# A change to a kernel

A Trainium2 kernel in raw Bass. Each change is traced through the code before it is run; then its result is given, and at the end why.

## The inputs

From the reference program:

~~~python
D_MODEL = 1024
BATCH = 1
SEQ = 256
DEPTH = 2
N_MIXERS = 2
N_CONV = (DEPTH + 1) // 2
N_NSA = DEPTH // 2
CONV_WIDTH = 31
HEAD_DIM = 64
N_HEADS = D_MODEL // HEAD_DIM
N_KV = 4
GROUP = N_HEADS // N_KV
CMP_BLOCK = 32
CMP_STRIDE = 16
CMP_HIDDEN = 256
SLC_BLOCK = 64
N_SEL = 16
WINDOW = 512
Q_BLOCK = 32
ROPE_THETA = 10000.0
NSA_IN = N_HEADS * HEAD_DIM + 6 * N_KV * HEAD_DIM + 3 * N_HEADS
N_GROUPS = 4
EXPERTS_PER_GROUP = 8
N_EXPERTS = N_GROUPS * EXPERTS_PER_GROUP
EXPERT_TOPK = 2
D_EXPERT = 512
EXPERT_BLOCK = 256
PLE_DIM = 256
EPS = 1e-6
NEG = -1e30
kernel_name = "hybrid_conv_nsa_hmoe_ple"
_drawn_inputs = setup_inputs
def setup_inputs(seed: int = 0) -> dict:
    key = jax.random.key(seed)
    ks = iter(jax.random.split(key, 40))
    D, F = D_MODEL, D_EXPERT
    def nrm(shape, fan_in):
        return jax.random.normal(next(ks), shape, jnp.float32) * (fan_in ** -0.5)
    def gain(shape):
        return 1.0 + 0.02 * jax.random.normal(next(ks), shape, jnp.float32)
    def small(shape, s=0.02):
        return s * jax.random.normal(next(ks), shape, jnp.float32)
    x = jax.random.normal(next(ks), (BATCH, SEQ, D), jnp.float32)
    p = jax.random.normal(next(ks), (DEPTH, BATCH, SEQ, PLE_DIM), jnp.float32)
    offset = jax.random.randint(next(ks), (BATCH, 1), 0, 1024, dtype=jnp.int32)
    positions = (offset + jnp.arange(SEQ, dtype=jnp.int32)[None, :]).astype(jnp.int32)
    return {
        "x": x, "p": p, "positions": positions,
        "g_mix": gain((DEPTH, D)), "g_ffn": gain((DEPTH, D)), "g_ple": gain((DEPTH, D)),
        "conv_w_pw1": nrm((N_CONV, D, 2 * D), D), "conv_b_pw1": small((N_CONV, 2 * D)),
        "conv_w_dw": nrm((N_CONV, CONV_WIDTH, D), CONV_WIDTH), "conv_b_dw": small((N_CONV, D)),
        "conv_ln_g": gain((N_CONV, D)), "conv_ln_b": small((N_CONV, D)),
        "conv_w_pw2": nrm((N_CONV, D, D), D), "conv_b_pw2": small((N_CONV, D)),
        "nsa_w_in": nrm((N_NSA, D, NSA_IN), D),
        "nsa_q_norm": gain((N_NSA, HEAD_DIM)), "nsa_k_norm": gain((N_NSA, 3, HEAD_DIM)),
        "nsa_cmp_pe": small((N_NSA, 2, CMP_BLOCK, HEAD_DIM), 0.1),
        "nsa_cmp_w1": nrm((N_NSA, 2, CMP_BLOCK * HEAD_DIM, CMP_HIDDEN), CMP_BLOCK * HEAD_DIM),
        "nsa_cmp_w2": nrm((N_NSA, 2, CMP_HIDDEN, HEAD_DIM), CMP_HIDDEN),
        "nsa_w_out": nrm((N_NSA, N_HEADS * HEAD_DIM, D), N_HEADS * HEAD_DIM),
        "moe_w_rg": nrm((DEPTH, D, N_GROUPS), D), "moe_b_rg": small((DEPTH, N_GROUPS), 0.01),
        "moe_w_re": nrm((DEPTH, D, N_EXPERTS), D), "moe_b_re": small((DEPTH, N_EXPERTS), 0.01),
        "moe_w_gate": nrm((DEPTH, N_EXPERTS, D, F), D), "moe_w_up": nrm((DEPTH, N_EXPERTS, D, F), D),
        "moe_w_down": nrm((DEPTH, N_EXPERTS, F, D), F),
        "ple_w_proj": nrm((DEPTH, PLE_DIM, D), PLE_DIM), "ple_w_gate": nrm((DEPTH, D, D), D),
    }
def setup_inputs(seed=0):
    import zlib
    import numpy as np
    out = dict(_drawn_inputs(seed))
    spreads = {}
    factors = {'g_ple': 8.0, 'nsa_q_norm': 8.0, 'nsa_k_norm': 8.0, 'moe_b_rg': 2.769, 'moe_b_re': 4.107}
    for name, (base, spread) in spreads.items():
        noise = np.random.default_rng([zlib.crc32(name.encode()), seed]).standard_normal(out[name].shape)
        drawn = base * np.exp(spread * noise) if base else spread * noise
        out[name] = __import__('jax').numpy.asarray(drawn.astype(out[name].dtype))
    for name, factor in factors.items():
        out[name] = (out[name] * factor).astype(out[name].dtype)
    return out
~~~

## The kernel

This version passes the check below. Parts that the changes do not touch are left out, as marked.

~~~python
from contextlib import ExitStack
import numpy as np
import concourse.bass as bass
from concourse import mybir
ALU = mybir.AluOpType
ACT = mybir.ActivationFunctionType
F32 = mybir.dt.float32
I32 = mybir.dt.int32
AX = mybir.AxisListType
P = 128
DEPTH = 2
D = 1024
T = 256
NT = T // P
KD = D // P
TAPS = 31
HEADS, DH, NKV = 16, 64, 4
CMP_STRIDE, CMP_BLOCK, CMP_HID = 16, 32, 256
NC_ = T // CMP_STRIDE - 1
NG, NE, NEG_E = 4, 32, 8
# ... lines 21 to 23 left out
EPS = 1e-6
NEG = -1e30
BIGI = 1000.0
MAGIC = 12582912.0
# ... lines 28 to 35 stand in the diff
BGU, BGX, BHT, BY = 4, 5, 6, 7
H_DVE = [0, 4, 6, 10, 14, 16, 20]
H_ACT = [0, 0, 2, 2, 2, 4, 4]
RS_BEFORE = [0, 2, 4, 6, 9, 11]
ROW_MIX, ROW_FFN, ROW_PLE, ROW_BPW1, ROW_BDW, ROW_LNG, ROW_LNB, NROWS = 0, 16, 32, 48, 64, 72, 80, 88
def build(nc, x, p, positions, g_mix, g_ffn, g_ple, conv_w_pw1, conv_b_pw1, conv_w_dw, conv_b_dw,
# ... lines 42 to 44 left out
    with ExitStack() as ctx:
        def sb(name, shape, dt=F32):
            return ctx.enter_context(nc.sbuf_tensor(name, shape, dt))
        def sem(name):
            return ctx.enter_context(nc.semaphore(name))
        PS = ctx.enter_context(nc.psum_tensor("PS", [P, 8, 512], F32))
# ... lines 51 to 53 left out
        hn = sb("hn", [P, NT, D])
        xnT = sb("xnT", [P, KD, T])
        ppw = sb("ppw", [P, 4096])
        ident = sb("ident", [P, P])
        ones = sb("ones", [P, P])
        upper = sb("upper", [P, P])
        cmask = sb("cmask", [P, 2, P])
        vecT = sb("vecT", [P, NROWS])
        g8 = sb("g8", [P, 2, 8])
        wr = sb("wr", [P, DEPTH, KD, NG + NE])
        rowb = sb("rowb", [1, DEPTH * (NG + NE)])
        rstd = sb("rstd", [P, 2, NT])
        iot = sb("iot", [P, 32])
        ioti = sb("ioti", [P, 32], I32)
        iot256 = sb("iot256", [P, 32])
        iote = sb("iote", [P, 32])
        diot = sb("diot", [P, 32])
        thr = sb("thr", [P, 7])
# ... lines 72 to 85 stand in the diff
        eqr = carve(512).rearrange("p (a t) -> p a t", a=2)
        wT = [carve(256) for _ in range(2)]
# ... lines 88 to 121 left out
        off[0] = 0
# ... lines 123 to 149 left out
        mcol = carve(8)
        Pb2 = carve(1536)
        off[0] = 0
        sgm = [carve(256) for _ in range(2)]
# ... lines 154 to 164 stand in the diff
        wproj = ppw[:, 2048:4096].rearrange("p (c d) -> p c d", c=2)
        pin = ppw[:, 0:512].rearrange("p (t d) -> p t d", t=NT)
# ... lines 167 to 171 left out
        def dense(buf):
            return buf.rearrange("p (k n) -> p k n", k=KD)
        WB = [wb[:, i, :] for i in range(3)]
        R0 = [ring[:, 0, 4096 * i:4096 * (i + 1)] for i in range(3)]
        R1 = [ring[:, 1, 4096 * i:4096 * (i + 1)] for i in range(3)]
        PW1 = [WB[0], WB[1], WB[2], R1[0]]
        PW2 = [R1[1], R1[2]]
        w_last = WB[1].rearrange("p (k f) -> p k f", k=8)
        cv0 = ppw[:, 0:KD * (T + TAPS - 1)].rearrange("p (k q) -> p k q", k=KD)
        cT = hn[:, :, :].rearrange("p t (k q) -> p (t k) q", q=T)
        S = ring[:, 1, :]
# ... lines 183 to 190 left out
        Pc = ppw[:, 3072:4096].rearrange("p (t n e) -> p t n e", t=2, n=16)
        pT = S[:, 3072:6144].rearrange("p (b n) -> p b n", b=2)
        Pb = [x_.rearrange("p (i n) -> p i n", i=2) for x_ in (ppw[:, 0:1536], ppw[:, 1536:3072], Pb2)]
# ... lines 194 to 207 stand in the diff
        gu_in = [sem(f"gu_in{i}") for i in range(2)]
        last_in = sem("last_in")
        dn_in = [sem(f"dn_in{i}") for i in range(2)]
        out_st = sem("out_st")
        c_pool, c_dve, c_act = sem("c_pool"), sem("c_dve"), sem("c_act")
        const_ok = sem("const_ok")
        vtr, vec_ok = sem("vtr"), sem("vec_ok")
        h_dve, h_act = sem("h_dve"), sem("h_act")
        ssq_ok, var_ok, rs_ok, hn_dve, hn_act, tr_ok = sem("ssq_ok"), sem("var_ok"), sem("rs_ok"), sem("hn_dve"), sem("hn_act"), sem("tr_ok")
        xt_dve, xt_act = sem("xt_dve"), sem("xt_act")
        pw1_mm, sig_ok, glu_ok, conv_ok, lnmm, ln_c, ln_sq, ln_r, silu_ok, out_mm = [
            sem(s) for s in ("pw1_mm", "sig_ok", "glu_ok", "conv_ok", "lnmm", "ln_c", "ln_sq",
                             "ln_r", "silu_ok", "out_mm")]
        ptr, pT_ok, pp_mm, pp_ok = sem("ptr"), sem("pT_ok"), sem("pp_mm"), sem("pp_ok")
# ... lines 222 to 250 left out
        def _(sp):
            def cols(w, n):
                return w.rearrange("(k p) n -> p k n", p=P)[:, :, 512 * n:512 * (n + 1)]
            def gate_up_load(L, e, to, g, done):
                sp.dma_start(to, (moe_w_gate, moe_w_up)[g][L, e].rearrange("(p k) f -> p (k f)", k=8)).then_inc(done, 16)
# ... lines 256 to 265 left out
            def experts(L):
# ... lines 267 to 269 left out
                if L == 1:
                    expert(1, NE - 2, 0, NE + NE - 3)
                    sp.wait_ge(gu_mm, NE + NE - 2)
                    gate_up_load(1, NE - 1, R1[1], 1, gu_in[1])
# ... lines 274 to 290 stand in the diff
                    o = P * (c0 % 4)
                    sp.dma_start(dense(PW1[2 * (c0 // 4) + g])[:, :, o:o + P * (c1 - c0)], w).then_inc(pw1_in[i], 16)
            for n in range(2):
                sp.dma_start(dense(PW2[n]), cols(conv_w_pw2[0], n)).then_inc(w2_in[n], 16)
            expert(0, 0, 0)
            sp.wait_ge(pw1_mm, 4)
# ... lines 297 to 308 stand in the diff
            for n, b in ((3, 0), (4, 1), (0, 2)):
                if n == 0:
                    sp.wait_ge(y_mm, NE - 1)
                sp.dma_start(dense(R0[b]), cols(nsa_w_in[0], n)).then_inc(in_in[n], 16)
# ... lines 313 to 315 left out
            sp.dma_start(pei[0:16, :, :], nsa_cmp_pe[0].rearrange("s (j u) e -> j s (u e)", u=2)).then_inc(att_in, 16)
            for m, v in enumerate((nsa_q_norm[0:1, :], nsa_k_norm[0, 1:2, :], nsa_k_norm[0, 2:3, :], nsa_k_norm[0, 0:1, :])):
                sp.dma_start(gn[:, m, :], v.broadcast_to([P, DH])).then_inc(att_in, 16)
            sp.dma_start(invb, inv_freq.broadcast_to([P, DH // 2])).then_inc(att_in, 16)
            for s in range(2):
                sp.dma_start(w2c[:, s, :, :], nsa_cmp_w2[0, s].rearrange("(c p) n -> p c n", p=P)).then_inc(att_in, 16)
            sp.wait_ge(pl_mm, 3)
            sp.dma_start(dense(WB[0]), cols(nsa_w_in[0], 1)).then_inc(in_in[1], 16)
            sp.wait_ge(pl_mm, 4)
            sp.dma_start(WB[1].rearrange("p (j n) -> p j n", j=16),
                         nsa_cmp_w1[0, 0].rearrange("(j p) n -> p j n", p=P)).then_inc(w2_in[0], 16)
# ... lines 327 to 353 left out
        def _(pe):
            def norm_T(a, t):
                pe.wait_ge(hn_act if t else hn_dve, a + 1)
                for k in range(KD):
                    i = pe.transpose(PS[:, 4 + 2 * t + k // 4, (k % 4) * P:(k % 4 + 1) * P],
                                     hn[:, t, k * P:(k + 1) * P], ident[:, :])
                    if k % 4 == 3:
                        i.then_inc(tr_ok, 1)
            def xnT_ready(a, k, t):
                pe.wait_ge(xt_dve if k < 4 else xt_act, 2 * a + t + 1)
            def tokens_out(w, bank, t, done, a=None, lhs=xnT, start=True):
                for k in range(KD):
                    if a is not None:
                        xnT_ready(a, k, t)
                    i = pe.matmul(PS[:, bank, :], lhs[:, k, t * P:(t + 1) * P], w[:, k, :],
# ... lines 369 to 375 stand in the diff
                i.then_inc(ptr, 1)
# ... lines 377 to 384 stand in the diff
                i.then_inc(pp_mm, 1)
# ... lines 386 to 419 stand in the diff
                        xnT_ready(0, k, 1)
# ... lines 421 to 452 stand in the diff
                    for j in range(4):
                        i = pe.matmul(PS[32 * j:32 * j + 32, BGX, 0:Q4].rearrange("q (p c) -> q p c", c=2), lhs[:, t, :], rows[:, j],
# ... lines 455 to 480 left out
            def scatter(w):
# ... lines 482 to 484 left out
                                      ysb[32 * j:32 * j + 32, :], start=False, stop=False, skip_group_check=True)
# ... lines 486 to 497 stand in the diff
                        xnT_ready(a, k, t)
                        i = pe.matmul(o, xnT[:, k, t * P:(t + 1) * P], wr[:, L, k, :], start=False, stop=(k == KD - 1))
# ... lines 500 to 504 left out
                pe.wait_ge(const_ok, 2)
# ... lines 506 to 515 left out
                def rows(v, bk):
# ... lines 517 to 625 left out
            def q_products(t):
                for n in range(2):
                    pe.wait_ge(in_in[n], 16)
# ... lines 629 to 637 left out
            for s in range(2):
                i = pe.transpose(PS[:, 7, 16 * s:16 * s + 16], pei[0:16, s, :], ident[0:16, 0:16])
# ... lines 640 to 646 stand in the diff
                    i = pe.matmul(PS[0:60, s, 0:256], Bc[:, s, j, :, :].rearrange("p g n -> p (g n)"), w1[:, j, :], start=(j == 0), stop=(j == 15))
# ... lines 648 to 750 left out
            for hp in range(8):
                if hp < 5:
                    scores(hp + 3)
                pv(hp)
# ... lines 755 to 768 stand in the diff
            g = nc.gpsimd
            own = [0]
            def link(i):
                own[0] += 1
                i.then_inc(c_pool, 1)
                pool.wait_ge(c_pool, own[0])
# ... lines 775 to 784 left out
            link(g.iota(ioti[:, :], pattern=[[1, 32]], base=0, channel_multiplier=0))
# ... lines 786 to 792 stand in the diff
            def build_sel(c32, to, count, base, ok):
# ... lines 794 to 799 left out
            def build_wT(cc, to, count, base, ok):
                g.tensor_scalar(eqr, srow, cc, None, ALU.is_equal).then_inc(count, 1)
# ... lines 802 to 805 left out
            def moe(L):
                g0 = (NE + 1) * L
                pool.wait_ge(const_ok, 2)
# ... lines 809 to 852 left out
            link(g.tensor_scalar(iot256[:, :], iot[:, :], 256.0, None, ALU.add))
# ... lines 854 to 876 stand in the diff
            rsqrt(5, rstd[:, 1, 0:1])
# ... lines 878 to 880 left out
            pool.wait_ge(h_dve, H_DVE[3])
            link(g.memset(mka, 0.0))
            link(g.memset(mk1, 1.0))
            for t in range(NT):
# ... lines 885 to 891 stand in the diff
                for s in range(2):
# ... lines 893 to 900 left out
        def _(act):
            own = [0]
            def link(i):
                own[0] += 1
                i.then_inc(c_act, 1)
                act.wait_ge(c_act, own[0])
            def norm_half(a):
                if a == 0:
                    act.wait_ge(x_in, 16 * NT)
                else:
                    act.wait_ge(h_dve, H_DVE[a])
                    if H_ACT[a]:
                        act.wait_ge(h_act, H_ACT[a])
                nc.scalar.activation(hn[:, 1, :], h[:, 1, :], ACT.Square, accum_out=rstd[:, 0, 1:2]).then_inc(ssq_ok, 1)
                act.wait_ge(rs_ok, RS_BEFORE[a] + 2)
                nc.scalar.activation(hn[:, 1, :], h[:, 1, :], ACT.Copy, scale=rstd[:, 1, 1:2]).then_inc(hn_act, 1)
            def xnT_copy(a, row, t):
                act.wait_ge(tr_ok, 4 * a + 2 * t + 2)
                for k in range(4, KD):
# ... lines 920 to 945 stand in the diff
                if c >= 2:
                    act.wait_ge(glu_ok, c - 1)
                nc.scalar.activation(sgm[c % 2], PS[:, c % 4, T:2 * T], ACT.Sigmoid,
# ... lines 949 to 967 stand in the diff
                nc.scalar.copy(pT2, PS[:, 4, :].rearrange("p (c q) -> p c q", c=2)).then_inc(pT_ok, 1)
                def products(n):
# ... lines 970 to 976 stand in the diff
                nc.scalar.activation(sm[:, 4, :], sm[:, 3, :], ACT.Exp).then_inc(rt_e, 1)
                products(1)
# ... lines 979 to 984 left out
                nc.scalar.copy(xg, PS[:, BGX, 0:Q4]).then_inc(xg_ok, 1)
                act.wait_ge(rt_row, 3 * L + 1)
                nc.scalar.copy(wrow, PS[:, 7, :].rearrange("p (a q) -> p a q", a=2)).then_inc(row_act, 1)
# ... lines 988 to 1101 left out
            for hp in range(8):
                if hp >= 1:
                    heads_out(hp - 1)
                for b in (1, 2):
                    act.wait_ge(t_mm, 3 * hp + b + 1)
                    nc.scalar.copy(pT[:, hp % 2, 512 * b:512 * (b + 1)], PS[:, 4 + b, :]).then_inc(pt_act, 1)
# ... lines 1108 to 1112 left out
        def _(dve):
            v = nc.vector
            own = [0]
            def link(i):
                own[0] += 1
                i.then_inc(c_dve, 1)
                dve.wait_ge(c_dve, own[0])
            def bc(ap, dims):
                return ap.broadcast_to(dims)
            def square_sum(a):
# ... lines 1123 to 1129 stand in the diff
                v.tensor_scalar(rstd[:, 1, t:t + 1], rstd[:, 0, t:t + 1], 1.0 / D, EPS, ALU.mult, ALU.add).then_inc(var_ok, 1)
            def scale_half(a):
                dve.wait_ge(rs_ok, RS_BEFORE[a] + 1)
                v.tensor_scalar(hn[:, 0, :], h[:, 0, :], rstd[:, 1, 0:1], None, ALU.mult).then_inc(hn_dve, 1)
            def xnT_copy(a, row, t):
                dve.wait_ge(tr_ok, 4 * a + 2 * t + 1)
                v.tensor_tensor(xnT[:, 0:4, t * P:(t + 1) * P], PS[:, 4 + 2 * t, :].rearrange("p (k q) -> p k q", k=4),
                                bc(vecT[:, row:row + 4].unsqueeze(2), [P, 4, P]), ALU.mult).then_inc(xt_dve, 1)
            def norm(a, row):
                square_sum(a)
                dve.wait_ge(ssq_ok, a + 1)
# ... lines 1141 to 1205 stand in the diff
                link(v.tensor_reduce(mx_, vals, AX.X, ALU.max))
                link(v.tensor_tensor(onehot, vals, bc(mx_.unsqueeze(2), [P, 2, n]), ALU.is_equal))
                link(v.tensor_tensor(onehot, onehot, bc(diot[:, 0:n].unsqueeze(1), [P, 2, n]), ALU.mult))
# ... lines 1209 to 1217 left out
            def hT_copy():
# ... lines 1219 to 1225 stand in the diff
                lg, le = R[:, :, 0:NG], R[:, :, NG:NG + NE]
                first_of(lg, sm[:, 0, :], og, sm[:, 1, :], NG)
# ... lines 1228 to 1232 left out
                v.tensor_tensor(dg, lg, bc(sm[:, 0, :].unsqueeze(2), [P, 2, NG]), ALU.subtract).then_inc(rt_d, 1)
# ... lines 1234 to 1237 left out
                v.tensor_tensor(sm[:, 3, :], sm[:, 6, :], sm[:, 2, :], ALU.subtract).then_inc(rt_d, 1)
# ... lines 1239 to 1312 left out
                for t in range(NT):
                    for n in range(2):
# ... lines 1315 to 1319 left out
                        hs = h[:, t, 512 * n:512 * (n + 1)]
# ... lines 1321 to 1390 left out
            for i_, (t, lo, n) in enumerate(((0, 16, 8), (1, 16, 8), (0, 0, 16), (1, 0, 16))):
# ... lines 1392 to 1399 left out
                x_ = raw[:, t, lo:lo + n, :]
                link(v.tensor_tensor(x_, x_, bc(ssn[:, 24:24 + n].unsqueeze(2), [P, n, 64]), ALU.mult))
                for m, lo2, nn in (((0, 0, 16),) if lo == 0 else ((1, 16, 4), (2, 20, 4))):
                    x_ = raw[:, t, lo2:lo2 + nn, :]
# ... lines 1404 to 1467 left out
            def factors(hp):
# ... lines 1469 to 1481 left out
                for i_ in range(2):
                    for t in range(2 - i_):
                        for s in range(2):
                            n = 4 * i_ + 2 * t + s
                            x_ = Pb[hp % 3][:, i_, 256 * t + 128 * (t + 1) * s:256 * t + 128 * (t + 1) * (s + 1)]
                            i = v.tensor_scalar(x_, x_, fac[:, hp % 2, n:n + 1], None, ALU.mult)
# ... lines 1488 to 1494 stand in the diff
            i.then_inc(sc_d, 1)
# ... lines 1496 to 1498 left out
            v.tensor_tensor(pc3, pc3, bc(cst[:, 0, :].unsqueeze(2), [P, 32, NC_]), ALU.subtract).then_inc(sc_d, 1)
# ... lines 1500 to 1508 left out
            v.tensor_tensor(Pc[:, :, :, 0:NC_], Pc[:, :, :, 0:NC_], bc(mk1.unsqueeze(2), [P, 2, 16, NC_]), ALU.mult).then_inc(sc_p, 1)
            dve.wait_ge(sct_mm, 1)
            v.tensor_copy(PcT[:, 2:4, :], PS[:, 5, :].rearrange("p (k q) -> p k q", k=2)).then_inc(pct_ok, 1)
            for hp in range(8):
# ... lines 1513 to 1516 left out
                    dve.wait_ge(o_mm, hp - 1)
# ... lines 1518 to 1528 stand in the diff
        'nsa_cmp_pe', 'nsa_cmp_w1', 'nsa_cmp_w2', 'nsa_w_out', 'moe_w_rg', 'moe_b_rg', 'moe_w_re', 'moe_b_re',
        'moe_w_gate', 'moe_w_up', 'moe_w_down', 'ple_w_proj', 'ple_w_gate']
# ... lines 1531 to 1546 left out
~~~

## The check

Each version is built for the chip and then run in the instruction-level simulator with its race detector on. The run must end, and the outputs must be finite and agree with the reference within bounds. A version can fail by a data race, a semaphore race, a deadlock, NaN or inf, wrong values, a read of memory that it has not written, or a refusal by the build. The simulator fills memory that was never written with NaN and refuses most reads of bytes that still belong to an earlier tile.

## Change 1, to the kernel above

~~~diff
--- before.py
+++ after.py
@@ -28,8 +28,11 @@
 TWO_PI = (6.28125, 1.9350051879882812e-3, 3.0199159819567e-7)
 PI_LO = 3.1415925
 PW1_PARTS = ((0, 1), (1, 2), (2, 4), (4, 8))
-PE_TAPS, POOL_TAPS = 6, 5
-N_VEC, N_MISC, N_ATT = 9, 8 + 6, 8
+PE_TAPS, STACK = 16, 4
+RUNS = PE_TAPS // STACK
+DVE_TAPS = TAPS - PE_TAPS
+XW = T + STACK * (RUNS - 1)
+N_VEC, N_MISC, N_ATT = 7, 8 + 6, 8
 SCALE = DH ** -0.5
 ROPE_THETA = 10000.0
 ACC = 0
@@ -72,14 +75,15 @@
         extc = sb("extc", [P, 1])
         nhalf = sb("nhalf", [P, 1])
         colp = sb("colp", [P, 1])
+        stk = sb("stk", [P, 32])
         xtot = sb("xtot", [P, 1])
         tab = sb("tab", [P, 2, NE], I32)
-        A = sb("arena", [P, 4424])
+        A = sb("arena", [P, 4400])
         off = [0]
         def carve(n):
             a = off[0]
             off[0] += n
-            assert off[0] <= 4424, off[0]
+            assert off[0] <= 4400, off[0]
             return A[:, a:a + n]
         srow = carve(512).rearrange("p (a t) -> p a t", a=2)
         wrow = carve(512).rearrange("p (a t) -> p a t", a=2)
@@ -154,11 +158,13 @@
         prow = carve(512)
         mu, var = prow[:, 0:256], prow[:, 256:512]
         wdw = carve(8 * TAPS).rearrange("p (c w) -> p c w", c=8)
-        accb = [carve(256) for _ in range(2)]
-        dgb = carve(2 * PE_TAPS * P).rearrange("p (b i q) -> p b i q", b=2, i=PE_TAPS)
-        pac = [ppw[:, 2304:2560], ppw[:, 2560:2816]]
-        ptm = ppw[:, 2816:3072]
-        bpw2 = carve(1024)[0:1, :]
+        accb = carve(256)
+        wst = carve(8 * 4 * RUNS).rearrange("p (q c m) -> p q c m", q=4, c=8)
+        xst = [x_.rearrange("p (q u) -> p q u", q=4) for x_ in (ppw[:, 2304:2304 + 4 * XW], carve(4 * XW))]
+        dgb = [x_.rearrange("p (q m s) -> p q m s", q=4, m=RUNS) for x_ in (ppw[:, 3392:3392 + 512], carve(512))]
+        npv = carve(256)
+        sqb = [carve(256) for _ in range(2)]
+        bpw2 = xnT[0:1, 4:8, :].rearrange("p k q -> p (k q)")
         wdw_rows = ppw[0:TAPS, 3072:4096]
         posi = sb("posi", [P, 4], I32)
         pp = ppw[:, 0:2048].rearrange("p (t d) -> p t d", t=NT)
@@ -194,14 +200,14 @@
         PcT = S[:, 6144:7168].rearrange("p (c q) -> p c q", c=4)
         qT = hn[:, :, :].rearrange("p t (k q) -> p (t k) q", q=T)
         kT = xnT[:, :, :].rearrange("p (s g) q -> p s g q", s=2)
-        x_in, vec_in, misc_in, p_in = sem("x_in"), sem("vec_in"), sem("misc_in"), sem("p_in")
+        x_in, vec_in, misc_in, emb_in = sem("x_in"), sem("vec_in"), sem("misc_in"), sem("emb_in")
         g8_in = sem("g8_in")
         pw1_in = [sem(f"pw1_in{i}") for i in range(4)]
         w2_in = [sem(f"w2_in{i}") for i in range(2)]
         ple_in = [sem(f"ple_in{i}") for i in range(2)]
-        proj_in = sem("proj_in")
-        att_in, gate_in, mask_ok = sem("att_in"), sem("gate_in"), sem("mask_ok")
-        tap_mm, dg_ok, ptap_ok, root_in, root_ok = sem("tap_mm"), sem("dg_ok"), sem("ptap_ok"), sem("root_in"), sem("root_ok")
+        att_in, gate_in = sem("att_in"), sem("gate_in")
+        tap_mm, dg_ok, wdw_in, root_in, root_ok = sem("tap_mm"), sem("dg_ok"), sem("wdw_in"), sem("root_in"), sem("root_ok")
+        xst_act, xst_dve = sem("xst_act"), sem("xst_dve")
         x_bld = sem("x_bld")
         pe_step, pool_step = sem("pe_step"), sem("pool_step")
         in_in = [sem(f"in_in{i}") for i in range(5)]
@@ -274,17 +280,10 @@
                     sp.wait_ge(y_mm, NE + NE - 2)
                     down_load(1, NE - 1, R1[2], dn_in[1])
             def embeddings(L):
-                sp.dma_start(pin, p[L, 0].rearrange("(t q) d -> q t d", q=P)).then_inc(p_in, 16)
-                sp.dma_start(wproj, ple_w_proj[L].rearrange("(c p) d -> p c d", p=P)).then_inc(proj_in, 16)
+                sp.dma_start(pin, p[L, 0].rearrange("(t q) d -> q t d", q=P)).then_inc(emb_in, 16)
+                sp.dma_start(wproj, ple_w_proj[L].rearrange("(c p) d -> p c d", p=P)).then_inc(emb_in, 16)
             for t in range(NT):
                 sp.dma_start(h[:, t, :], x[0, t * P:(t + 1) * P, :]).then_inc(x_in, 16)
-            for r, v in ((ROW_MIX, g_mix), (ROW_FFN, g_ffn), (ROW_PLE, g_ple), (ROW_BPW1, conv_b_pw1),
-                         (ROW_BDW, conv_b_dw), (ROW_LNG, conv_ln_g), (ROW_LNB, conv_ln_b)):
-                rows = v.shape[0] * v.shape[1] // P
-                sp.dma_start(prow[r:r + rows, 0:P], v.rearrange("l (r c) -> (l r) c", c=P)).then_inc(vec_in, 16)
-            sp.dma_start(g8[:, :, :], g_ffn.rearrange("l (p k) -> p l k", k=8)).then_inc(g8_in, 16)
-            sp.dma_start(wdw_rows, conv_w_dw[0]).then_inc(vec_in, 16)
-            sp.dma_start(bpw2, conv_b_pw2).then_inc(vec_in, 16)
             for i, (c0, c1) in enumerate(PW1_PARTS):
                 for g in range(2):
                     w = conv_w_pw1[0].rearrange("(k p) n -> p k n", p=P)[:, :, D * g + P * c0:D * g + P * c1]
@@ -297,12 +296,14 @@
             for n in range(2):
                 sp.dma_start(dense(WB[n]), cols(ple_w_gate[0], n)).then_inc(ple_in[n], 16)
             sp.wait_ge(pw1_mm, 8)
+            sp.dma_start(bpw2, conv_b_pw2).then_inc(w2_in[0], 16)
+            gate_up_load(0, 1, R1[0], 0, gu_in[1])
             sp.dma_start(dense(WB[2]), cols(nsa_w_in[0], 2)).then_inc(in_in[2], 16)
-            gate_up_load(0, 1, R1[0], 0, gu_in[1])
             sp.wait_ge(conv_ok, KD)
             embeddings(0)
+            sp.wait_ge(out_mm, 3)
+            gate_up_load(0, 1, R1[1], 1, gu_in[1])
             sp.wait_ge(out_mm, 4)
-            gate_up_load(0, 1, R1[1], 1, gu_in[1])
             down_load(0, 1, R1[2], dn_in[1])
             experts(0)
             sp.wait_ge(gu_mm, NE - 1)
@@ -369,7 +370,7 @@
                                   start=start and k == 0, stop=(k == KD - 1))
                 i.then_inc(done, 1)
             def embeddings_T(L):
-                pe.wait_ge(p_in, 16 * (L + 1))
+                pe.wait_ge(emb_in, 32 * (L + 1))
                 for c in range(2):
                     for t in range(NT):
                         i = pe.transpose(PS[:, 4, (2 * c + t) * P:(2 * c + t + 1) * P], pin[:, t, c * P:(c + 1) * P], ident[:, :])
@@ -377,8 +378,7 @@
             def embedding_product(L, n, t):
                 if (n, t) == (0, 0):
                     pe.wait_ge(pT_ok, L + 1)
-                    pe.wait_ge(proj_in, 16 * (L + 1))
-                    pe.wait_ge(h_dve, H_DVE[3 * L + 1] - 2)
+                    pe.wait_ge(h_dve, H_DVE[3 * L + 1])
                 for c in range(2):
                     i = pe.matmul(PS[:, 2 * n + t, :], pT2[:, c, t * P:(t + 1) * P],
                                   wproj[:, c, 512 * n:512 * (n + 1)], start=(c == 0), stop=(c == 1))
@@ -386,34 +386,45 @@
             pe.wait_ge(const_ok, 1)
             pe.wait_ge(vec_in, 16 * N_VEC)
             pe.transpose(PS[:, 0, 0:NROWS], prow[0:NROWS, 0:P], ident[0:NROWS, 0:NROWS]).then_inc(vtr, 1)
+            norm_T(0, 0)
+            norm_T(0, 1)
+            pe.wait_ge(wdw_in, 16)
             for c in range(KD):
                 i = pe.transpose(PS[:, 2, c * TAPS:(c + 1) * TAPS], wdw_rows[:, c * P:(c + 1) * P],
                                  ident[0:TAPS, 0:TAPS])
             i.then_inc(vtr, 1)
-            norm_T(0, 0)
-            norm_T(0, 1)
             def taps(c):
-                pe.wait_ge(glu_ok, c + 1)
                 pe.wait_ge(dg_ok, c + 1)
                 if c >= 2:
                     pe.wait_ge(conv_ok, c - 1)
-                for i_ in range(PE_TAPS):
-                    w = TAPS - PE_TAPS + i_
-                    i = pe.matmul(PS[:, 4 + c % 2, 0:T], dgb[:, c % 2, i_, :], cv0[:, c, w:w + T],
-                                  start=(i_ == 0), stop=(i_ == PE_TAPS - 1))
+                pe.wait_ge(xst_act, c + 1)
+                pe.wait_ge(xst_dve, c + 1)
+                for m in range(RUNS):
+                    for q in range(4):
+                        i = pe.matmul(PS[32 * q:32 * q + 32, 4 + c % 2, 0:T], dgb[c % 2][:, q, m, :],
+                                      xst[c % 2][:, q, STACK * m:STACK * m + T], start=(m == 0), stop=(m == RUNS - 1))
                 i.then_inc(tap_mm, 1)
-            def channel_sum(c):
-                pe.wait_ge(conv_ok, c + 1)
+            def pivot_sum():
+                pe.wait_ge(conv_ok, 1)
+                pe.matmul(PS[:, 6, T:2 * T], ones[:, :], cT[:, 0, :], start=True, stop=True).then_inc(lnmm, 1)
+            def channel_sums(c):
+                if c < 2:
+                    pe.wait_ge(ln_c, c + 1)
+                else:
+                    pe.wait_ge(conv_ok, c + 1)
                 i = pe.matmul(PS[:, 6, 0:T], ones[:, :], cT[:, c, :], start=(c == 0), stop=(c == KD - 1))
                 if c == KD - 1:
                     i.then_inc(lnmm, 1)
+                pe.wait_ge(ln_sq, c + 1)
+                i = pe.matmul(PS[:, 7, 0:T], ones[:, :], sqb[c % 2], start=(c == 0), stop=(c == KD - 1))
+                i.then_inc(lnmm, 1)
             for c in range(KD):
                 part = (0, 1, 2, 2, 3, 3, 3, 3)[c]
                 pe.wait_ge(pw1_in[part], 32)
                 if c >= 4:
                     pe.wait_ge(glu_ok, c - 3)
-                else:
-                    pe.wait_ge(vec_ok, 2)
+                elif c >= 1:
+                    pe.wait_ge(vec_ok, 3)
                 for g in range(2):
                     w = dense(PW1[2 * (c // 4) + g])
                     for k in range(KD):
@@ -421,32 +432,33 @@
                         i = pe.matmul(PS[:, c % 4, g * T:(g + 1) * T], w[:, k, (c % 4) * P:(c % 4 + 1) * P],
                                       xnT[:, k, :], start=(k == 0), stop=(k == KD - 1))
                 i.then_inc(pw1_mm, 1)
+                if c == 2:
+                    pivot_sum()
                 if c >= 1:
                     taps(c - 1)
                 if c >= 3:
-                    channel_sum(c - 3)
-            taps(KD - 1)
+                    channel_sums(c - 3)
+            channel_sums(KD - 3)
+            pe.wait_ge(w2_in[0], 32)
             for n in range(2):
                 for t in range(NT):
                     pe.matmul(PS[:, 2 * n + t, :], ones[0:1, :], bpw2[:, 512 * n:512 * (n + 1)], start=True, stop=False)
-            for c in range(KD - 3, KD):
-                channel_sum(c)
-            for c in range(KD):
-                pe.wait_ge(ln_sq, c + 1)
-                i = pe.matmul(PS[:, 7, 0:T], ones[:, :], xnT[:, c, :], start=(c == 0), stop=(c == KD - 1))
-            i.then_inc(lnmm, 1)
-            for n in range(2):
-                pe.wait_ge(w2_in[n], 16)
-                for t in range(NT):
-                    if (n, t) == (1, 1):
+            taps(KD - 1)
+            for c in range(KD - 2, KD):
+                channel_sums(c)
+            pe.wait_ge(w2_in[1], 16)
+            for t in range(NT):
+                for n in range(2):
+                    if (t, n) == (1, 0):
                         embeddings_T(0)
+                    if (t, n) == (1, 1):
+                        pe.wait_ge(pT_ok, 1)
+                        norm_T(1, 0)
                     for k in range(KD):
-                        pe.wait_ge(silu_ok, k + 1)
-                        i = pe.matmul(PS[:, 2 * n + t, :], cT[:, k, t * P:(t + 1) * P], dense(PW2[n])[:, k, :],
+                        pe.wait_ge(silu_ok, KD * t + k + 1)
+                        i = pe.matmul(PS[:, 2 * n + t, :], xnT[:, k, t * P:(t + 1) * P], dense(PW2[n])[:, k, :],
                                       start=False, stop=(k == KD - 1))
                     i.then_inc(out_mm, 1)
-            embedding_product(0, 0, 0)
-            embedding_product(0, 0, 1)
             def gather(lhs):
                 for t in range(NT):
                     rows = hn[:, t, :].rearrange("q (p j c) -> q j p c", j=4, c=2)
@@ -486,12 +498,14 @@
                 return i
             def moe(L):
                 a = 3 * L + 1
-                norm_T(a, 0)
-                norm_T(a, 1)
                 pe.wait_ge(misc_in, 16 * N_MISC)
                 xnT_ready(a, 4, 0)
                 xnT_ready(a, 0, 0)
                 for t in range(NT):
+                    if t == 1:
+                        embedding_product(L, 0, 0)
+                        embedding_product(L, 0, 1)
+                        norm_T(a, 1)
                     o = PS[:, BGU, 64 * t:64 * t + 36]
                     pe.matmul(o, ones[0:1, :], rowb[0:1, 36 * L:36 * (L + 1)], start=True, stop=False)
                     for k in range(KD):
@@ -640,7 +654,7 @@
             i.then_inc(xpt_mm, 1)
             q_products(1)
             for s in range(2):
-                pe.wait_ge(w2_in[s], 32)
+                pe.wait_ge(w2_in[s], 48 - 16 * s)
                 pe.wait_ge(B_ok, s + 1)
                 w1 = (WB[1] if s == 0 else WB[2]).rearrange("p (j n) -> p j n", j=16)
                 for j in range(16):
@@ -755,14 +769,15 @@
                 if hp < 7:
                     probs_T(hp + 1)
             pe.wait_ge(o_ok, 8)
-            for n in range(2):
-                pe.wait_ge(in_in[n], 32)
-                for t in range(NT):
-                    if (n, t) == (1, 1):
+            for t in range(NT):
+                for n in range(2):
+                    pe.wait_ge(in_in[n], 32)
+                    if (t, n) == (1, 0):
                         embeddings_T(1)
+                    if (t, n) == (1, 1):
+                        pe.wait_ge(pT_ok, 2)
+                        norm_T(4, 0)
                     tokens_out(dense(WB[n]), 2 * n + t, t, out_mm, lhs=OT)
-            embedding_product(1, 0, 0)
-            embedding_product(1, 0, 1)
             moe(1)
         @block.gpsimd
         def _(pool):
@@ -786,7 +801,8 @@
             link(g.tensor_copy(iot[:, :], ioti[:, :]))
             for q in range(4):
                 link(g.iota(ioti[32 * q:32 * q + 32, 0:1], pattern=[[0, 1]], base=0, channel_multiplier=1))
-            g.tensor_copy(colp[:, :], ioti[:, 0:1]).then_inc(const_ok, 1)
+            link(g.tensor_copy(colp[:, :], ioti[:, 0:1]))
+            g.memset(mcol[:, 6:7], 0.0).then_inc(const_ok, 1)
             def rsqrt(n, x):
                 pool.wait_ge(var_ok, n)
                 g.tensor_tensor(x, x, nhalf[0:x.shape[0], 0:1].broadcast_to(list(x.shape)), ALU.pow).then_inc(rs_ok, 1)
@@ -854,23 +870,14 @@
             link(g.tensor_scalar(iote[:, :], iot[:, :], 256.0, None, ALU.mult))
             link(g.tensor_scalar(diot[:, :], iot[:, :], -1.0, float(NE), ALU.mult, ALU.add))
             g.tensor_scalar(thr[:, :], iot[:, 1:8], float(SLOTS), None, ALU.mult).then_inc(const_ok, 1)
+            link(g.tensor_scalar(stk[:, :], iot[:, :], colp[:, 0:1], None, ALU.is_equal))
+            pool.wait_ge(vec_ok, 3)
             for c in range(KD):
-                pool.wait_ge(glu_ok, c + 1)
                 if c >= 2:
-                    pool.wait_ge(conv_ok, c - 1)
-                for i_ in range(POOL_TAPS):
-                    w = TAPS - PE_TAPS - POOL_TAPS + i_
-                    u = cv0[:, c, w:w + T]
-                    if i_ == 0:
-                        g.tensor_scalar(pac[c % 2], u, wdw[:, c, w:w + 1], None, ALU.mult).then_inc(c_pool, 1)
-                        own[0] += 1
-                    else:
-                        link(g.tensor_scalar(ptm, u, wdw[:, c, w:w + 1], None, ALU.mult))
-                        i = g.tensor_tensor(pac[c % 2], pac[c % 2], ptm, ALU.add)
-                        if i_ < POOL_TAPS - 1:
-                            link(i)
-                i.then_inc(ptap_ok, 1)
-                pool.wait_ge(ptap_ok, c + 1)
+                    pool.wait_ge(tap_mm, c - 1)
+                shape = [P, 4, RUNS, 32]
+                g.tensor_tensor(dgb[c % 2], stk[:, :].unsqueeze(1).unsqueeze(1).broadcast_to(shape),
+                                wst[:, :, c, :].unsqueeze(3).broadcast_to(shape), ALU.mult).then_inc(dg_ok, 1)
             rsqrt(3, rstd[:, 1, 0:1])
             rsqrt(4, rstd[:, 1, 1:2])
             moe(0)
@@ -885,7 +892,7 @@
                 for m, f in ((mka, NEG), (mk1, 0.0)):
                     link(g.affine_select(out=m[:, t, :], in_=m[:, t, :], compare_op=ALU.is_ge, fill=f,
                                          base=t * P - (CMP_BLOCK - 1), pattern=[[-CMP_STRIDE, NC_]], channel_multiplier=1))
-            g.memset(mcol[:, 2:3], 0.0).then_inc(mask_ok, 1)
+            g.memset(mcol[:, 2:3], 0.0).then_inc(const_ok, 1)
             rsqrt(9, mcol[0:60, 1:2])
             for hp in range(8):
                 pool.wait_ge(s_fac, hp + 1)
@@ -920,26 +927,41 @@
                     i = nc.scalar.activation(xnT[:, k, t * P:(t + 1) * P], PS[:, 5 + 2 * t, (k - 4) * P:(k - 3) * P], ACT.Copy,
                                              scale=vecT[:, row + k:row + k + 1])
                 i.then_inc(xt_act, 1)
-            def norm(a, row, then=None):
+            def norm(a, row):
                 norm_half(a)
                 if a == 0:
-                    act.wait_ge(vec_ok, 2)
+                    act.wait_ge(vec_ok, 1)
                 for t in range(NT):
                     xnT_copy(a, row, t)
-                if then is not None:
-                    then()
             def fill2(dst, src):
                 act.dma_start(dst, src, allow_slow_non_contiguous=True).then_inc(misc_in, 16)
-            for L in range(DEPTH):
-                fill2(wr[:, L, :, 0:NG], moe_w_rg[L].rearrange("(k p) n -> p k n", p=P))
-                fill2(wr[:, L, :, NG:], moe_w_re[L].rearrange("(k p) n -> p k n", p=P))
-                fill2(rowb[0:1, 36 * L:36 * L + NG], moe_b_rg[L:L + 1, :])
-                fill2(rowb[0:1, 36 * L + NG:36 * (L + 1)], moe_b_re[L:L + 1, :])
-            for t in range(NT):
-                fill2(posi[:, t:t + 1], positions[0:1, t * P:(t + 1) * P].rearrange("o q -> q o"))
-            for g in range(NKV):
-                fill2(posi[NC_ * g:NC_ * (g + 1), 2:3],
-                      positions[0:1, CMP_BLOCK - 1:T:CMP_STRIDE].rearrange("o q -> q o"))
+            def small_loads(c):
+                if c in (2, 3):
+                    L = c - 2
+                    fill2(wr[:, L, :, 0:NG], moe_w_rg[L].rearrange("(k p) n -> p k n", p=P))
+                    fill2(wr[:, L, :, NG:], moe_w_re[L].rearrange("(k p) n -> p k n", p=P))
+                    fill2(rowb[0:1, 36 * L:36 * L + NG], moe_b_rg[L:L + 1, :])
+                    fill2(rowb[0:1, 36 * L + NG:36 * (L + 1)], moe_b_re[L:L + 1, :])
+                elif c == 4:
+                    for t in range(NT):
+                        fill2(posi[:, t:t + 1], positions[0:1, t * P:(t + 1) * P].rearrange("o q -> q o"))
+                elif c == 5:
+                    for g in range(NKV):
+                        fill2(posi[NC_ * g:NC_ * (g + 1), 2:3],
+                              positions[0:1, CMP_BLOCK - 1:T:CMP_STRIDE].rearrange("o q -> q o"))
+            def squares(c):
+                if c < 2:
+                    act.wait_ge(ln_c, c + 1)
+                else:
+                    act.wait_ge(conv_ok, c + 1)
+                    act.wait_ge(lnmm, c)
+                nc.scalar.activation(sqb[c % 2], cT[:, c, :], ACT.Square).then_inc(ln_sq, 1)
+            for r, v in ((ROW_MIX, g_mix), (ROW_FFN, g_ffn), (ROW_PLE, g_ple), (ROW_BPW1, conv_b_pw1),
+                         (ROW_BDW, conv_b_dw), (ROW_LNG, conv_ln_g), (ROW_LNB, conv_ln_b)):
+                rows = v.shape[0] * v.shape[1] // P
+                act.dma_start(prow[r:r + rows, 0:P], v.rearrange("l (r c) -> (l r) c", c=P)).then_inc(vec_in, 16)
+            act.dma_start(wdw_rows, conv_w_dw[0]).then_inc(wdw_in, 16)
+            act.dma_start(g8[:, :, :], g_ffn.rearrange("l (p k) -> p l k", k=8)).then_inc(g8_in, 16)
             norm(0, ROW_MIX)
             for c in range(KD):
                 act.wait_ge(pw1_mm, c + 1)
@@ -949,19 +971,25 @@
                                      bias=vecT[:, ROW_BPW1 + 8 + c:ROW_BPW1 + 9 + c]).then_inc(sig_ok, 1)
                 if c >= 2:
                     act.wait_ge(tap_mm, c - 1)
-                for i_ in range(PE_TAPS):
-                    w = TAPS - PE_TAPS + i_
-                    i = nc.scalar.activation(dgb[:, c % 2, i_, :], ident[:, :], ACT.Copy, scale=wdw[:, c, w:w + 1])
-                i.then_inc(dg_ok, 1)
-            for c in range(KD):
-                act.wait_ge(ln_c, c + 1)
-                nc.scalar.activation(xnT[:, c, :], cT[:, c, :], ACT.Square).then_inc(ln_sq, 1)
+                act.wait_ge(glu_ok, c + 1)
+                for j in range(STACK - 1):
+                    for q in range(4):
+                        i = nc.scalar.copy(xst[c % 2][32 * j:32 * j + 32, q, :],
+                                           cv0[32 * q:32 * q + 32, c, DVE_TAPS + j:DVE_TAPS + j + XW])
+                i.then_inc(xst_act, 1)
+                if c >= 2:
+                    squares(c - 2)
+                small_loads(c)
+            for c in range(KD - 2, KD):
+                squares(c)
             act.wait_ge(root_in, 1)
             nc.scalar.activation(var, var, ACT.Sqrt).then_inc(root_ok, 1)
-            for c in range(KD):
-                act.wait_ge(ln_r, c + 1)
-                nc.scalar.activation(cT[:, c, :], cT[:, c, :], ACT.Silu, scale=vecT[:, ROW_LNG + c:ROW_LNG + c + 1],
-                                     bias=vecT[:, ROW_LNB + c:ROW_LNB + c + 1]).then_inc(silu_ok, 1)
+            for t in range(NT):
+                for c in range(KD):
+                    act.wait_ge(ln_r, KD * t + c + 1)
+                    q = slice(t * P, (t + 1) * P)
+                    nc.scalar.activation(xnT[:, c, q], cT[:, c, q], ACT.Silu, scale=vecT[:, ROW_LNG + c:ROW_LNG + c + 1],
+                                         bias=vecT[:, ROW_LNB + c:ROW_LNB + c + 1]).then_inc(silu_ok, 1)
             def moe(L):
                 a = 3 * L + 1
                 act.wait_ge(ptr, L + 1)
@@ -970,7 +998,10 @@
                     for t in range(NT):
                         act.wait_ge(pp_mm, 4 * L + 2 * n + t + 1)
                         nc.scalar.copy(pp[:, t, 512 * n:512 * (n + 1)], PS[:, 2 * n + t, :]).then_inc(pp_ok, 1)
-                norm(a, ROW_FFN + 8 * L, lambda: products(0))
+                xnT_copy(a, ROW_FFN + 8 * L, 0)
+                norm_half(a)
+                xnT_copy(a, ROW_FFN + 8 * L, 1)
+                products(0)
                 act.wait_ge(rt_d, 2 * L + 1)
                 nc.scalar.activation(eg, dg, ACT.Exp).then_inc(rt_e, 1)
                 act.wait_ge(rt_d, 2 * L + 2)
@@ -1123,7 +1154,7 @@
                 if a > 0 and H_ACT[a]:
                     dve.wait_ge(h_act, H_ACT[a])
                 if a > 0:
-                    dve.wait_ge(h_dve, H_DVE[a] - (2 if a == 3 else 0))
+                    dve.wait_ge(h_dve, H_DVE[a] - (2 if a in (1, 3, 4) else 0))
                 link(v.tensor_tensor_reduce(hn[:, 0, :], h[:, 0, :], h[:, 0, :], 1.0, 0.0, ALU.mult, ALU.add, rstd[:, 0, 0:1]))
                 mean_square(0)
             def mean_square(t):
@@ -1141,65 +1172,96 @@
                 mean_square(1)
                 scale_half(a)
                 if a == 0:
-                    first_columns()
+                    dve.wait_ge(vtr, 1)
+                    v.tensor_copy(vecT[:, :], PS[:, 0, 0:NROWS]).then_inc(vec_ok, 1)
+                    dve.wait_ge(vec_ok, 1)
                 for t in range(NT):
                     xnT_copy(a, row, t)
             def first_columns():
-                dve.wait_ge(vtr, 1)
-                v.tensor_copy(vecT[:, :], PS[:, 0, 0:NROWS]).then_inc(vec_ok, 1)
                 dve.wait_ge(vtr, 2)
-                v.tensor_copy(wdw, PS[:, 2, 0:8 * TAPS].rearrange("p (c w) -> p c w", c=8)).then_inc(vec_ok, 1)
-                dve.wait_ge(vec_ok, 2)
+                taps = PS[:, 2, 0:8 * TAPS].rearrange("p (c w) -> p c w", c=8)
+                link(v.tensor_copy(wdw, taps))
+                for j in range(STACK):
+                    for q in range(4):
+                        i = v.tensor_copy(wst[32 * j:32 * j + 32, q, :, :],
+                                          taps[32 * q:32 * q + 32, :, DVE_TAPS + j::STACK])
+                i.then_inc(vec_ok, 2)
+                dve.wait_ge(vec_ok, 3)
                 link(v.memset(cv0[:, :, 0:TAPS - 1], 0.0))
             dve.wait_ge(x_in, 16 * NT)
             norm(0, ROW_MIX)
+            first_columns()
             def glu(c):
                 dve.wait_ge(sig_ok, c + 1)
                 v.scalar_tensor_tensor(out=cv0[:, c, TAPS - 1:], in0=PS[:, c % 4, 0:T],
                                        scalar=vecT[:, ROW_BPW1 + c:ROW_BPW1 + c + 1], in1=sgm[c % 2],
                                        op0=ALU.add, op1=ALU.mult).then_inc(glu_ok, 1)
-            glu(0)
+            def stack_copies(c):
+                if c >= 2:
+                    dve.wait_ge(tap_mm, c - 1)
+                j = STACK - 1
+                for q in range(4):
+                    i = v.tensor_copy(xst[c % 2][32 * j:32 * j + 32, q, :],
+                                      cv0[32 * q:32 * q + 32, c, DVE_TAPS + j:DVE_TAPS + j + XW])
+                i.then_inc(xst_dve, 1)
+            def taps_out(c):
+                dve.wait_ge(tap_mm, c + 1)
+                v.tensor_tensor(cT[:, c, :], PS[:, 4 + c % 2, 0:T], cT[:, c, :], ALU.add).then_inc(conv_ok, 1)
             for c in range(KD):
+                glu(c)
                 dve.wait_ge(glu_ok, c + 1)
+                stack_copies(c)
+                if c >= 1:
+                    taps_out(c - 1)
                 if c == 0:
                     dve.wait_ge(tr_ok, 4)
-                nv = TAPS - PE_TAPS - POOL_TAPS
-                for w in range(nv):
-                    o = cT[:, c, :] if w % 2 == 0 else accb[0]
+                if c == 2:
+                    dve.wait_ge(conv_ok, 2)
+                    dve.wait_ge(lnmm, 1)
+                    link(v.tensor_scalar(npv, PS[:, 6, T:2 * T], -1.0 / P, None, ALU.mult))
+                    for k in range(2):
+                        v.tensor_tensor(cT[:, k, :], cT[:, k, :], npv, ALU.add).then_inc(ln_c, 1)
+                for w in range(DVE_TAPS):
+                    o = cT[:, c, :] if w % 2 == 0 else accb
                     u = cv0[:, c, w:w + T]
                     if w == 0:
                         i = v.tensor_scalar(o, u, wdw[:, c, w:w + 1], vecT[:, ROW_BDW + c:ROW_BDW + c + 1], ALU.mult, ALU.add)
-                    elif w == 1:
+                    elif w == 1 and c < 2:
                         i = v.tensor_scalar(o, u, wdw[:, c, w:w + 1], None, ALU.mult)
                     else:
-                        i = v.scalar_tensor_tensor(out=o, in0=u, scalar=wdw[:, c, w:w + 1], in1=o, op0=ALU.mult, op1=ALU.add)
+                        i = v.scalar_tensor_tensor(out=o, in0=u, scalar=wdw[:, c, w:w + 1], in1=npv if w == 1 else o,
+                                                   op0=ALU.mult, op1=ALU.add)
                     i.then_inc(c_dve, 1)
                     own[0] += 1
                     if w >= 1:
                         dve.wait_ge(c_dve, own[0] - 1)
-                if c + 1 < KD:
-                    glu(c + 1)
                 dve.wait_ge(c_dve, own[0])
-                dve.wait_ge(tap_mm, c + 1)
-                dve.wait_ge(ptap_ok, c + 1)
-                link(v.tensor_tensor(accb[1], PS[:, 4 + c % 2, 0:T], pac[c % 2], ALU.add))
-                link(v.tensor_tensor(cT[:, c, :], cT[:, c, :], accb[0], ALU.add))
-                v.tensor_tensor(cT[:, c, :], cT[:, c, :], accb[1], ALU.add).then_inc(conv_ok, 1)
-                dve.wait_ge(conv_ok, c + 1)
-            dve.wait_ge(lnmm, 1)
+                link(v.tensor_tensor(cT[:, c, :], cT[:, c, :], accb, ALU.add))
+            taps_out(KD - 1)
+            dve.wait_ge(lnmm, KD + 1)
+            dve.wait_ge(conv_ok, KD)
+            dve.wait_ge(ln_c, 2)
+            msq = sgm[0]
             link(v.tensor_scalar(mu, PS[:, 6, 0:T], 1.0 / D, None, ALU.mult))
+            link(v.tensor_tensor(msq, mu, mu, ALU.mult))
+            link(v.tensor_scalar(msq, msq, -EPS, None, ALU.add))
+            dve.wait_ge(lnmm, KD + 2)
+            v.scalar_tensor_tensor(out=var, in0=PS[:, 7, 0:T], scalar=1.0 / D, in1=msq, op0=ALU.mult, op1=ALU.subtract).then_inc(root_in, 1)
             for c in range(KD):
                 v.tensor_tensor(cT[:, c, :], cT[:, c, :], mu, ALU.subtract).then_inc(ln_c, 1)
-            dve.wait_ge(lnmm, 2)
-            v.tensor_scalar(var, PS[:, 7, 0:T], 1.0 / D, EPS, ALU.mult, ALU.add).then_inc(root_in, 1)
-            dve.wait_ge(root_ok, 1)
-            link(v.reciprocal(var, var))
-            dve.wait_ge(ln_c, KD)
+                if c == 1:
+                    dve.wait_ge(root_ok, 1)
+                    link(v.reciprocal(var[:, 0:P], var[:, 0:P]))
+                if c >= 1:
+                    for k in ((0, 1) if c == 1 else (c,)):
+                        dve.wait_ge(ln_c, k + 3)
+                        v.tensor_tensor(cT[:, k, 0:P], cT[:, k, 0:P], var[:, 0:P], ALU.mult).then_inc(ln_r, 1)
+            link(v.reciprocal(var[:, P:], var[:, P:]))
             for c in range(KD):
-                v.tensor_tensor(cT[:, c, :], cT[:, c, :], var, ALU.mult).then_inc(ln_r, 1)
-            for n in range(2):
-                for t in range(NT):
-                    dve.wait_ge(out_mm, 2 * n + t + 1)
+                v.tensor_tensor(cT[:, c, P:], cT[:, c, P:], var[:, P:], ALU.mult).then_inc(ln_r, 1)
+            def add_mixer(L, t):
+                for n in range(2):
+                    dve.wait_ge(out_mm, 4 * L + 2 * t + n + 1)
                     hs = h[:, t, 512 * n:512 * (n + 1)]
                     v.tensor_tensor(hs, PS[:, 2 * n + t, :], hs, ALU.add).then_inc(h_dve, 1)
             def first_of(vals, mx_, onehot, key, n):
@@ -1219,7 +1281,16 @@
                 return v.tensor_copy(hT, PS[:, BHT, 0:128].rearrange("p (c s) -> p c s", c=2))
             def moe(L):
                 a = 3 * L + 1
-                norm(a, ROW_FFN + 8 * L)
+                add_mixer(L, 0)
+                if L == 0:
+                    dve.wait_ge(silu_ok, 2 * KD)
+                square_sum(a)
+                scale_half(a)
+                xnT_copy(a, ROW_FFN + 8 * L, 0)
+                add_mixer(L, 1)
+                dve.wait_ge(ssq_ok, a + 1)
+                mean_square(1)
+                xnT_copy(a, ROW_FFN + 8 * L, 1)
                 dve.wait_ge(const_ok, 2)
                 dve.wait_ge(rt_mm, L + 1)
                 R = PS[:, BGU, 0:128].rearrange("p (t e) -> p t e", t=2)
@@ -1488,7 +1559,7 @@
                 i.then_inc(s_sclv, 1)
             maxes(0)
             link(v.memset(Pc[:, :, :, NC_:], 0.0))
-            dve.wait_ge(mask_ok, 1)
+            dve.wait_ge(const_ok, 3)
             dve.wait_ge(sc_mm, 1)
             i = v.tensor_tensor(Pc[:, :, :, 0:NC_], PS[:, 7, :].rearrange("p (t m n) -> p t m n", t=NT, m=HEADS)[:, :, :, 0:NC_],
                                 bc(mka.unsqueeze(2), [P, NT, HEADS, NC_]), ALU.add)
@@ -1518,11 +1589,6 @@
                 v.tensor_copy(pT[:, hp % 2, 0:512], PS[:, 4, :]).then_inc(pt_dve, 1)
                 if hp < 7:
                     factors(hp + 1)
-            for n in range(2):
-                for t in range(NT):
-                    dve.wait_ge(out_mm, 4 + 2 * n + t + 1)
-                    hs = h[:, t, 512 * n:512 * (n + 1)]
-                    v.tensor_tensor(hs, PS[:, 2 * n + t, :], hs, ALU.add).then_inc(h_dve, 1)
             moe(1)
 _INS = ['x', 'p', 'positions', 'g_mix', 'g_ffn', 'g_ple', 'conv_w_pw1', 'conv_b_pw1', 'conv_w_dw', 'conv_b_dw',
         'conv_ln_g', 'conv_ln_b', 'conv_w_pw2', 'conv_b_pw2', 'nsa_w_in', 'nsa_q_norm', 'nsa_k_norm',
~~~

### Trace

1. The hunks, in order.
- Constants: PE_TAPS 16, STACK 4, RUNS 4, DVE_TAPS 15, XW 268, N_VEC 7.
- `stk` is added and the arena shrinks 4424→4400.
- Convolution carves change: `wst`, `xst`, `dgb`, `npv`, `sqb`; `bpw2` moves into `xnT`.
- Semaphores: `emb_in`, `wdw_in`, `xst_act` and `xst_dve` come; `p_in`, `proj_in`, `mask_ok` and `ptap_ok` go.
- SP: small loads leave; `bpw2` and R1 loads are reordered.
- PE: stacked taps, pivot sum, channel sums, t-major output products, `norm_T` split around the router and in attention's tail.
- Pool: `stk`, `dgb`, const_ok merged.
- ACT: vector loads, stacking copies, squares, half-wise silu into `xnT`.
- DVE: `first_columns`, the tap loop, LayerNorm, `add_mixer`.

2. Space. The convolution layout is sgm 512, prow 512, wdw 248, accb 256, wst 128, xst[1] 1072, dgb[1] 512, npv 256, sqb 512: 4008 of 4400. SBUF changes by +128−96 = +32 bytes per partition. The large buffers in bytes: h, hn, xnT 24576; ppw 16384; ring 98304; wb 49152 (sizes inferred from the views); arena 17600. That is 206016. The named small ones add about 6700, giving about 212700 against about 208 KiB. Tight, and padding and unseen carves cannot be totalled; nothing printed exceeds the limit.

3. ppw overlaps. cv0 ends at 8·286 = 2288, xst[0] is 2304..3376, dgb[0] 3392..3904. `wdw_rows` at 3072..4096 overlaps both. Does a writer come before the transposes finish? Pool waits `vec_ok, 3`, which follows `dve.wait_ge(vtr, 2)`. ACT waits `glu_ok, c + 1`, after `first_columns`. DVE's own copies follow it too. Closed.

4. Tap arithmetic. `taps[32q.., :, DVE_TAPS + j::STACK]` gives 15,19,23,27 for j=0 and 18,22,26,30 for j=3: four each, as wst needs. xst partition 32j+r at column 4m+t holds cv0[32q+r, 15+j+4m+t]; the weight is tap 15+j+4m. The last copy reads 18..286, the exact width. `stk` is iot == colp, with colp = partition mod 32, so output s selects r=s. Each product has K=128, M=32 into PS[32q:32q+32]. `start=(m == 0)` fires once in each quadrant, and the Trainium skill's PSUM page makes the zero region a bank × the quadrants written, so the four groups do not clear each other. Taps 0..14 remain on DVE. Sound.

5. Buffer rotation. dgb, xst (ACT and DVE) each wait `tap_mm, c - 1` for c≥2: at c=2, taps(0) has finished. PE waits dg_ok, xst_act and xst_dve at c+1. PSUM bank 4+c%2 is guarded by `conv_ok, c - 1`. At c=7 these are 6, 8, 8, 8. Closed. `then_inc(vec_ok, 2)` makes vec_ok 3 in one increment on the last of DVE's copies; the skill's quick reference says compute semaphores go by 1, but the programming text says "can". This leaves a small doubt over the build, not a shown fault.

6. First banks. c=0 no longer waits vec_ok. It writes bank 0, which `v.tensor_copy(vecT…)` reads. `xnT_ready(0, k, 1)` needs xt_dve 2, and DVE's xnT_copy follows `dve.wait_ge(vec_ok, 1)`. Bank 2, holding the tap columns, is written at c=2 after `vec_ok, 3`. Closed.

7. The pivot. PE at c=2 waits conv_ok 1 (taps_out(0), DVE trip 1), raises lnmm to 1, then does taps(1). DVE trip 2 does taps_out(1), waits conv_ok 2 and lnmm 1, forms npv, and shifts cT[0], cT[1], with ln_c to 2. For c≥2, tap w=1 adds npv. All channels shift by one value per token, which LayerNorm removes. PE reads cT[0] before the shift by lnmm 1. Is there a cycle? DVE trip 2 needs tap_mm 2, which needs xst 2 and dg_ok 2, all from trip 1. None.

8. Sums. squares(c) for c≥2 waits lnmm c: pivot 1 plus channel_sums(0..c−2), c−1 of them. Exactly sqb[c%2] is free. lnmm after channel_sums(6) is 8, then 9 from bank 6, 10 from bank 7; DVE waits 9 for mu and 10 for var. Late trips: channel_sums(4) at PE c=7 needs ln_sq 5, from ACT c=6. squares(7) needs conv_ok 8 and lnmm 7, from channel_sums(5), already issued before taps(7). No wait cycle.

9. Bias products now precede taps(7). Could bank 3 still be read by glu(7)? channel_sums(5) waits ln_sq 6; squares(5) sits after ACT's `glu_ok, 8`. So PE has an indirect order behind glu(7). bpw2 lands after `pw1_mm, 8`, when xnT is no longer read, and `w2_in[0], 32` covers both loads. The silu writes over those bytes depend on ln_r, behind lnmm 10, behind the bias products; the skill's TensorE page has matmuls complete in program order. The later counts are 48 and 32. Closed.

10. LayerNorm. msq = mu²−EPS, var = ssq/D − msq = variance + EPS. ln_c starts at 2, so cT[k] is at k+3, as waited. At c=1 DVE waits root_ok, takes the first reciprocal half and scales k=0,1; later trips scale k=c. The second half begins after ln_c 10. ln_r is 8 then 16, matching `KD * t + c + 1`.

11. Output and FFN norm. out_mm order is t0n0, t0n1, t1n0, t1n1, as add_mixer waits. PW2[0] is finished at 3 and PW2[1] at 4, matching the R1[1] and R1[2] loads. cT is hn: square_sum overwrites hn[0] after `silu_ok, 2 * KD`; ACT overwrites hn[1] after its own silus. norm_T(1,0) uses banks 4,5 after pT_ok. xnT's t=0 half is rewritten only after tr_ok, behind PE's t=0 products.

12. Handshake. DVE: mean_square(0), rs_ok 3, hn_dve 2, then tr_ok 5. PE: embeddings_T, out t1n0, norm_T(1,0), out t1n1. DVE then adds t=1; h_dve 4 releases ACT's square and PE's embedding products; ssq_ok 2 and var_ok 4 give rs_ok 4; hn_act 2 releases norm_T(1,1). PE's t=0 router waits only on half 0. Router bank 4 is free through xt_dve 3. No cycle. In layer 1, h_dve 12 and 14 play the same parts and qT/kT readers precede on PE.

13. Remaining places. emb_in 32 per layer covers both loads; N_MISC is 8+2+4 = 14. const_ok goes 1, 2, 3 on Pool alone. `g.memset(mcol[:, 6:7], 0.0)` writes the arena while ACT loads prow[:, 0:128] at columns 512..640; mcol's offset is left out. Other convolution writers follow const_ok 1. OT's place, and any SP wait on out_mm for WB reuse in layer 1, are also left out; t-major order would need 7 for WB[0]. Nothing printed shows a fault.

14. Weighing. Riskiest is the early bias write into banks 0–3, closed by `pe.wait_ge(ln_sq, c + 1)` behind ACT's `glu_ok, 8`. Residual doubts are unseen out_mm waits and offsets, the tight space, and the increment of 2. The forecast is a pass.

Verdict before the run: it passes the check (chance of passing: 75 in 100).

### Result

The version passed the check. It also gave the right result on a Trainium2 chip.

## Why change 1 passed

A near version failed with a data race:

~~~text
RaceCondition: Single-core race (core 0)
WRITE(hn) without proper synchronization with prior op READ(hn) which is Activation instruction #155, but this WRITE is only synchronized with Activation instructions through #154.
Prior Instruction I-3910 : ACT Activation wait:S[ln_r]>=9 out=[dt.float32@xnT_set+128:[[2048, 128], [1, 128]]] in=[dt.float32@hn_set+128:[[2048, 128], [1, 128]], dt.float32@vecT_set+80:[[88, 128], [1, 1]], dt.float32@vecT_set+72:[[88, 128], [1, 1]], 0] func=ActivationFunctionType.Silu  update:S[silu_ok]++1
[cut]
~~~

From that version to this one:

~~~diff
--- before.py
+++ after.py
@@ -1283,4 +1283,6 @@
                 a = 3 * L + 1
                 add_mixer(L, 0)
+                if L == 0:
+                    dve.wait_ge(silu_ok, 2 * KD)
                 square_sum(a)
                 scale_half(a)
~~~

The near version broke where the half-by-half LayerNorm hands over to the next norm. `cT` is a view of `hn`: 256 columns per channel block, so blocks 0 to 3 lie in `hn[:, 0, :]`. DVE's `square_sum(a)` overwrites that half.

`add_mixer(0, 0)` waits only for `out_mm` 2. The t=0 products behind it wait `silu_ok, KD * t + k + 1`, so at most 8. ACT's last eight Silus, for t=1, may still be reading `cT`. `dve.wait_ge(silu_ok, 2 * KD)` orders all 16 before the overwrite.

The near version differs only by lacking that wait. Its message names a Silu waiting `ln_r` 9 and reading `hn_set+128` for 128 columns: t=1, channel block 0, the ninth Silu, Activation #155. Synchronization reached only #154, the eighth. The message does not print the writing line; it is likely the square in `square_sum`.

The rule comes from the message and the code: an overwrite must be ordered after the last reader, not merely after readers of the other half. Layer 1 needs no such wait, since `cT` is not used there.

The trace in hindsight. The forecast was right. Step 11 decided it: "square_sum overwrites hn[0] after `silu_ok, 2 * KD`". Step 14 instead ranked the early bias write as riskiest, which step 9 had closed.



Step 2's total and step 13's `mcol` offset, OT's place and SP waits rested on left-out lines. The pass settles, for the build and the checker, the tight space, the `then_inc(vec_ok, 2)` increment and those unseen waits. The chip run gave the right result too.

To carry over. When a stage is split into halves so that the next one starts after the first, check every overwrite of a shared buffer against the second half's readers: a wait passed through the first half's products covers only the first half's reads.
